# A change to a kernel

A Trainium2 kernel in raw Bass. Each change is traced through the code before it is run; then its result is given, and at the end why.

## The inputs

From the reference program:

~~~python
D_MODEL = 1024
BATCH = 1
SEQ = 512
DEPTH = 2
N_MEM = 256
N_EVEN = (DEPTH + 1) // 2
N_ODD = DEPTH // 2
ALPHA = (2.0 * DEPTH) ** 0.25
BETA = (8.0 * DEPTH) ** -0.25
LN_EPS = 1e-5
NEG = -1e30
POOL_WIDTH = D_MODEL // 2
POOL_WINDOWS = (2, 4, 8, 16)
POOL_GROUP = POOL_WIDTH // len(POOL_WINDOWS)
NSA_HEADS = 8
NSA_KV_HEADS = 2
NSA_HEAD_DIM = (D_MODEL // 2) // NSA_HEADS
NSA_GROUP = NSA_HEADS // NSA_KV_HEADS
CMP_BLOCK = 32
CMP_STRIDE = 16
SEL_BLOCK = 64
SEL_COUNT = 16
WINDOW = 512
Q_BLOCK = 128
N_BRANCH = 3
FORCE_SCORE = 1e4
ROPE_THETA = 500000.0
ROT_DIM = NSA_HEAD_DIM // 4
Q_WIDTH = NSA_HEADS * NSA_HEAD_DIM
KV_WIDTH = NSA_KV_HEADS * NSA_HEAD_DIM
GATE_WIDTH = NSA_HEADS * N_BRANCH
EVEN_SPLITS = (POOL_WIDTH, Q_WIDTH, GATE_WIDTH) + (KV_WIDTH,) * (2 * N_BRANCH)
EVEN_IN_WIDTH = sum(EVEN_SPLITS)
RNN_WIDTH = 1280
RNN_BLOCKS = 10
RNN_BLOCK_W = RNN_WIDTH // RNN_BLOCKS
CONV_WIDTH = 4
LRU_C = 8.0
X_HEADS = 4
X_HEAD_DIM = D_MODEL // X_HEADS
~~~

The reference program's inputs, by name, type and shape:

~~~text
x: float32 [1, 512, 1024]
mem: float32 [1, 256, 1024]
positions: int32 [1, 512]
e_w_in: float32 [1, 1024, 1816]
e_pool_w: float32 [1, 4, 128, 128]
e_pool_scale: float32 [1, 512]
e_cmp_pos_k: float32 [1, 32, 64]
e_cmp_pos_v: float32 [1, 32, 64]
e_cmp_wk: float32 [1, 2048, 64]
e_cmp_wv: float32 [1, 2048, 64]
e_w_out: float32 [1, 1024, 1024]
o_w_in: float32 [1, 1024, 2560]
o_conv_w: float32 [1, 4, 1280]
o_conv_b: float32 [1, 1280]
o_wa: float32 [1, 10, 128, 128]
o_ba: float32 [1, 1280]
o_wx: float32 [1, 10, 128, 128]
o_bx: float32 [1, 1280]
o_lambda: float32 [1, 1280]
o_w_out: float32 [1, 1280, 1024]
x_wq: float32 [2, 1024, 1024]
x_wkv: float32 [2, 1024, 2048]
x_wo: float32 [2, 1024, 1024]
f_w_up: float32 [2, 1024, 5632]
f_w_down: float32 [2, 2816, 1024]
ln_g: float32 [2, 3, 1024]
ln_b: float32 [2, 3, 1024]
~~~

## The kernel

This version passes the check below. Parts that the changes do not touch are left out, as marked.

~~~python
from contextlib import ExitStack
import numpy as np
import concourse.bass as bass
from concourse import mybir
F32 = mybir.dt.float32
F32R = mybir.dt.float32r
BF16 = mybir.dt.bfloat16
I32 = mybir.dt.int32
ALU = mybir.AluOpType
ACT = mybir.ActivationFunctionType
AX = mybir.AxisListType
P = 128
D = 1024
KT = D // P
SEQ = 512
TT = SEQ // P
MEM = 256
MT = MEM // P
DEPTH = 2
ALPHA = (2.0 * DEPTH) ** 0.25
EPS = 1e-5
NEG = -1e30
WINDOWS = (2, 4, 8, 16)
HEADS, KV_HEADS, HD = 8, 2, 64
# ... lines 25 to 38 left out
BANK = 512
RING = 4
C_ID = 0
# ... lines 42 to 44 left out
C_CMASK = C_INVF + HALF
C_ROWOK = C_CMASK + TT * 32
C_END = C_ROWOK + TT
V_POSK, V_POSV = 0, CMP_BLOCK
V_PSCALE = 2 * CMP_BLOCK
V_CONVW = V_PSCALE + 4
V_CONVB = V_CONVW + CONV * RT
V_BA = V_CONVB + RT
V_BX = V_BA + RT
# ... lines 54 to 59 left out
def shape_constants():
# ... lines 61 to 67 left out
    for t in range(TT):
        ends = np.arange(32) * CMP_STRIDE + CMP_BLOCK - 1
        tok = t * P + np.arange(P)
        c[:, C_CMASK + t * 32:C_CMASK + (t + 1) * 32] = np.where(ends[None, :] <= tok[:, None], 0.0, NEG)
        c[:, C_ROWOK + t] = tok >= CMP_BLOCK - 1
    return c
def plan_groups():
    g = [("x0", 0, 4, 4), ("x1", 0, 4, 4), ("small", 0, 1, 0)]
    g += [("ein0", KT, 4, 0), ("ein1", KT, 4, 0), ("ein2", KT, 4, 0), ("ein3", KT, 3, 0)]
    g += [("mix", 0, 4, 4), ("tq", 0, 4, 0), ("tk", 0, 4, 0), ("cmp", 0, 3, 0), ("tkc", 0, 2, 0)]
    g += [("attn", 0, 0, 0), ("to", 0, 4, 4)]
    g += [("eout0", KT, 0, 4), ("eout1", KT, 0, 4)]
    g += [("tm", 0, 4, 4)]
    g += [("k0_0", KT, 4, 0), ("k0_1", KT, 4, 0), ("v0_0", KT, 2, 0), ("v0_1", KT, 2, 0)]
    for l in range(DEPTH):
        if l:
            g += [("oin0", KT, 4, 0), ("oin1", KT, 4, 0), ("ra0", 0, 4, 0), ("ia0", 0, 4, 0)]
            g += [("oin2", KT, 4, 0), ("ra1", 0, 4, 0), ("ia1", 0, 4, 0)]
            g += [("oin3", KT, 4, 0), ("ra2", 0, 2, 0), ("ia2", 0, 2, 0), ("oin4", KT, 4, 0)]
            g += [("oout0", RT, 0, 4), ("oout1", RT, 0, 4)]
        g += [(f"ln{l}0_0", 0, 4, 4), (f"ln{l}0_1", 0, 4, 4)]
        g += [(f"q{l}_0", KT, 4, 0), (f"q{l}_1", KT, 4, 0), (f"xattn{l}", 0, 0, 0)]
        g += [(f"xo{l}_0", 0, 4, 4), (f"xo{l}_1", 0, 4, 4)]
# ... lines 91 to 100 left out
PLAN = plan_groups()
INDEX = {name: i for i, (name, _, _, _) in enumerate(PLAN)}
CHUNK0 = {name: sum(k for _, k, _, _ in PLAN[:i]) for name, i in INDEX.items()}
ACT_BEFORE = {name: sum(a for _, _, a, _ in PLAN[:i]) for name, i in INDEX.items()}
DVE_BEFORE = {name: sum(v for _, _, _, v in PLAN[:i]) for name, i in INDEX.items()}
ACT_AFTER = {name: ACT_BEFORE[name] + PLAN[i][2] for name, i in INDEX.items()}
DVE_AFTER = {name: DVE_BEFORE[name] + PLAN[i][3] for name, i in INDEX.items()}
# ... lines 108 to 116 left out
    qb, b, _, heads = UNITS[u]
    return [(kb, r) for kb in range(1 if b == "cmp" else qb + 1) for r in range(heads)]
PT_BEFORE = [sum((len(unit_blocks(v)) + 3) // 4 for v in range(u)) for u in range(len(UNITS) + 1)]
def hybrid_trunk(nc, a, out):
    ctx = ExitStack()
    with ctx:
# ... lines 123 to 130 left out
        x_res, _ = place("x_res", [P, TT, D], F32)
        fm_hi, _ = place("fm_hi", [P, KT, SEQ], F32R)
        fm_lo, _ = place("fm_lo", [P, KT, SEQ], F32R)
        w_raw, _ = place("w_raw", [P, RING, COLS], F32)
        w_hi, _ = place("w_hi", [P, RING, COLS], F32R)
        w_lo, _ = place("w_lo", [P, RING, COLS], F32R)
        k_mem, _ = place("k_mem", [P, KT, MEM], F32)
        v_mem, o_v = place("v_mem", [P, MT, D], F32)
        consts, _ = place("consts", [P, C_END], F32)
        chan, _ = place("chan", [P, V_END], F32)
        ident_b, _ = place("ident_b", [P, P], BF16)
        causal_b, _ = place("causal_b", [P, P], BF16)
        cmask_b, _ = place("cmask_b", [P, TT, 32], BF16)
        stats, _ = place("stats", [P, TT, 2, 6], F32)
        mv, _ = place("mv", [P, TT, 2], F32)
        lnc, _ = place("lnc", [P, 4, TT], F32)
        negmax, _ = place("negmax", [P, 2, HEADS], F32)
        rowsum, _ = place("rowsum", [P, 2, HEADS], F32)
        weight, _ = place("weight", [P, 2, HEADS], F32)
        gates, _ = place("gates", [P, TT, GATES], F32)
        kcT, _ = place("kcT", [P, KV_HEADS, NCMP], F32)
        vc_tok, _ = place("vc_tok", [NCMP, KV_HEADS * HD], F32)
        trig, _ = place("trig", [P, 2, TT + 1, HALF], F32)
        lru_c, _ = place("lru_c", [P, 2, RT], F32)
        ln_g, o_ln = place("ln_g", [P, D], F32)
        ln_b, _ = place("ln_b", [P, D], F32)
        cur[0] = o_ln + 10 * 2 * P * 4
        m0 = cur[0]
        mem_hi, _ = place("mem_hi", [P, KT, MEM], F32R)
        mem_lo, _ = place("mem_lo", [P, KT, MEM], F32R)
        G = cur[0]
# ... lines 162 to 183 left out
        mem_tok = at("mem_tok", [P, MT, D], F32, G)
# ... lines 185 to 196 left out
        R = m0
# ... lines 198 to 200 left out
        tm = at("tm", [P, 4, SEQ], F32, R + 16512 + 2 * 8192)
# ... lines 202 to 209 left out
        ps = ctx.enter_context(nc.psum_tensor("ps", [P, 8, BANK], F32))
        def sem(name):
            return ctx.enter_context(nc.semaphore(name))
        w_landed = [sem(f"w_landed{i}") for i in range(RING)]
        s_x = [sem(f"s_x{t}") for t in range(TT)]
        s_consts, s_mem, s_rows, s_pos = sem("s_consts"), sem("s_mem"), sem("s_rows"), sem("s_pos")
        s_cmpw, s_poolw, s_lnp, s_wgates, s_posb = sem("s_cmpw"), sem("s_poolw"), sem("s_lnp"), sem("s_wgates"), sem("s_posb")
        s_out = sem("s_out")
        w_rounded, w_split, w_used = sem("w_rounded"), sem("w_split"), sem("w_used")
        filled = sem("filled")
        evac_a, evac_d = sem("evac_a"), sem("evac_d")
        a_chain, d_chain = sem("a_chain"), sem("d_chain")
        tables_ready, cols_ready = sem("tables_ready"), sem("cols_ready")
        ang_ready, trig_ready = sem("ang_ready"), sem("trig_ready")
        pooled_ready, q_ready, kdup_ready, rawpos_ready = sem("pooled_ready"), sem("q_ready"), sem("kdup_ready"), sem("rawpos_ready")
        kcdup_ready = sem("kcdup_ready")
        scored, maxed, exped = sem("scored"), sem("maxed"), sem("exped")
        turned, pt_d, summed, pv_done, o_evac, o_ready = sem("turned"), sem("pt_d"), sem("summed"), sem("pv_done"), sem("o_evac"), sem("o_ready")
# ... lines 228 to 233 stand in the diff
        sp_ready, sp_exp, lru_ready, pads_ready, keep_ready = sem("sp_ready"), sem("sp_exp"), sem("lru_ready"), sem("pads_ready"), sem("keep_ready")
        block = ctx.enter_context(nc.Block())
        ident = consts[:, C_ID:C_ID + P]
        def chunk_sources():
            def rows(w, k, cols, n):
                return [(w[k * P:(k + 1) * P, cols:cols + n], 0, n)]
            for name, steps, _, _ in PLAN:
# ... lines 241 to 270 left out
        LANDS = [0] * RING
        LANDED = []
        for c, pieces in enumerate(CHUNKS):
            LANDS[c % RING] += 16 * len(pieces)
            LANDED.append(LANDS[c % RING])
# ... lines 276 to 282 stand in the diff
            sp.dma_start(consts[:, :], a["consts"]).then_inc(s_consts, 16)
            for t in range(TT):
                sp.dma_start(x_res[:, t, :], a["x"][0, t * P:(t + 1) * P, :]).then_inc(s_x[t], 16)
            sp.dma_start(pos_i[:, 0:TT], a["positions"][0].rearrange("(t p) -> p t", p=P),
                         allow_slow_non_contiguous=True).then_inc(s_pos, 16)
            sp.dma_start(pos_i[0:NCMP, TT:TT + 1],
                         a["positions"][0, CMP_BLOCK - 1:SEQ].rearrange("(n o) -> n o", o=1)[::CMP_STRIDE, :],
                         allow_slow_non_contiguous=True).then_inc(s_pos, 16)
            sp.dma_start(rows_posk[:, 0, :], a["e_cmp_pos_k"][0]).then_inc(s_rows, 16)
            sp.dma_start(rows_posk[:, 1, :], a["e_cmp_pos_k"][0]).then_inc(s_rows, 16)
            sp.dma_start(rows_posv[:, 0, :], a["e_cmp_pos_v"][0]).then_inc(s_rows, 16)
            sp.dma_start(rows_posv[:, 1, :], a["e_cmp_pos_v"][0]).then_inc(s_rows, 16)
            sp.dma_start(rows_ps[:, :], a["e_pool_scale"][0].rearrange("(g p) -> g p", p=P)).then_inc(s_rows, 16)
# ... lines 296 to 301 left out
            def weights(first, last):
                for c in range(first, last):
                    if c >= RING:
                        sp.wait_ge(w_split, c - RING + 1)
                    for src, o, n in CHUNKS[c]:
                        sp.dma_start(w_raw[:, c % RING, o:o + n], src).then_inc(w_landed[c % RING], 16)
            def ln_params(l, i):
                sp.dma_start(ln_g[:, :], a["ln_g"][l, i].partition_broadcast(P)).then_inc(s_lnp, 16)
                sp.dma_start(ln_b[:, :], a["ln_b"][l, i].partition_broadcast(P)).then_inc(s_lnp, 16)
            weights(0, CHUNK0["ein1"])
            for half in (0, 1):
                for n, name in enumerate(("e_cmp_wk", "e_cmp_wv")):
                    sp.dma_start(cmp_w[half * HD:(half + 1) * HD, n, :, :],
                                 a[name][0].rearrange("(l d) e -> d l e", d=HD)).then_inc(s_cmpw, 16)
            sp.dma_start(pool_w[:, :, :], a["e_pool_w"][0].rearrange("g c d -> c g d")).then_inc(s_poolw, 16)
            ln_params(0, 0)
            weights(CHUNK0["ein1"], CHUNK0["k0_0"])
# ... lines 319 to 331 stand in the diff
            weights(CHUNK0["oin1"], CHUNK0["oout0"])
# ... lines 333 to 346 stand in the diff
        def _(pool):
            for c in range(len(CHUNKS)):
                s, n = c % RING, WIDTH[c]
# ... lines 350 to 352 left out
        def group_filled(eng, name):
            if PLAN[INDEX[name]][1]:
                eng.wait_ge(w_used, CHUNK0[name] + PLAN[INDEX[name]][1])
            else:
                eng.wait_ge(filled, TURNED[name])
# ... lines 358 to 360 left out
        def bank(name, j):
            return ps[:, 4 * (INDEX[name] % 2) + j, :]
        def fm_target(tile_hi, name, j):
            t, k = 2 * int(name[-1] if name != "tm" else 0) + j // 2, 4 * (j % 2)
            return tile_hi[:, k:k + 4, t * P:(t + 1) * P]
        def quarter(p):
            return p.rearrange("p (k s) -> p k s", s=P)
        @block.tensor
        def _(pe):
            def begin(name):
                i = INDEX[name]
                if i >= 2:
                    before = PLAN[i - 2][0]
                    evacuated(before)
                return 4 * (i % 2)
            def evacuated(name):
                if ACT_AFTER[name]:
                    pe.wait_ge(evac_a, ACT_AFTER[name])
                if DVE_AFTER[name]:
                    pe.wait_ge(evac_d, DVE_AFTER[name])
# ... lines 381 to 388 left out
            def turn_tokens(name, tok, tiles):
                b0 = begin(name)
                for i, t in enumerate(tiles):
                    for k in range(KT):
                        last = turn(ps[:, b0 + 2 * i + k // 4, (k % 4) * P:(k % 4 + 1) * P], tok[:, t, k * P:(k + 1) * P])
                last.then_inc(filled, 1)
            fm = (fm_hi, fm_lo)
            mem = (mem_hi, mem_lo)
            def product(name, act, tokens, feature_major, col0=(0, P, 2 * P, 3 * P), ready=None, order=None):
                b0, steps = begin(name), PLAN[INDEX[name]][1]
                hi, lo = act
# ... lines 400 to 421 left out
            turn_tokens("x1", x_res, (2, 3))
            b0 = begin("small")
            pe.wait_ge(s_rows, 16 * (5 + CONV + 4))
            turn(ps[:, b0, V_POSK:V_POSK + CMP_BLOCK], rows_posk[:, :, :].rearrange("l a d -> l (a d)"), CMP_BLOCK)
            turn(ps[:, b0, V_POSV:V_POSV + CMP_BLOCK], rows_posv[:, :, :].rearrange("l a d -> l (a d)"), CMP_BLOCK)
            turn(ps[:, b0, V_PSCALE:V_PSCALE + 4], rows_ps[:, :], 4)
            turn(ps[:, b0, V_CONVW:V_END], rows_rg[:, :], V_END - V_CONVW).then_inc(filled, 1)
            evacuated("x1")
            product("ein0", fm, SEQ, True)
            product("ein1", fm, SEQ, False)
            product("ein2", fm, SEQ, False)
            product("ein3", fm, SEQ, True, (0, GATES, GATES + P))
            b0 = begin("mix")
            pe.wait_ge(s_poolw, 16)
            pe.wait_ge(pooled_ready, 4)
            for g in range(4):
                last = nc.tensor.matmul(ps[:, b0 + g, :], pool_w[:, g, :], pool_in[:, g, PAD:], start=True, stop=True)
            last.then_inc(filled, 1)
            b0 = begin("tq")
# ... lines 441 to 445 left out
            b0 = begin("tk")
# ... lines 447 to 453 left out
            b0 = begin("cmp")
# ... lines 455 to 466 left out
            b0 = begin("tkc")
# ... lines 468 to 473 left out
            def scores(u):
                qb, b, h0, heads = UNITS[u]
                b0 = 2 * (u % 2)
# ... lines 477 to 481 left out
                for hh in range(h0, h0 + heads):
                    half = slice((hh % 2) * HD, (hh % 2 + 1) * HD)
                    q, g, bank_ = qT[half, hh // 2, qb * P:(qb + 1) * P], hh // GROUP, b0 + hh % 2
                    if b == "cmp":
                        c0 = (hh // 2) * 32
                        last = nc.tensor.matmul(ps[:, bank_, c0:c0 + NCMP], q, kcT[half, g, :], start=False, stop=True,
                                                skip_group_check=True)
                    else:
                        n = (qb + 1) * P
                        nc.tensor.matmul(ps[:, bank_, :n], q, kT[half, BRANCHES.index(b), g, :n], start=True, stop=False,
                                         skip_group_check=True)
# ... lines 493 to 495 left out
            def turn_probs(u):
# ... lines 497 to 500 left out
                for j in range(0, len(blocks), 4):
# ... lines 502 to 504 left out
                    for jj, (kb, r) in enumerate(blocks[j:j + 4]):
                        p = probs_of(u, r)[:, kb * P:kb * P + n]
                        last = nc.tensor.matmul(ps[0:n, 4 + i % 2, jj * P:(jj + 1) * P], p, ident, start=True, stop=True,
                                                is_transpose=True if n == P else None)
# ... lines 509 to 535 left out
            b0 = 4 * (INDEX["to"] % 2)
            for t in range(TT):
                for k in range(4):
                    last = turn(ps[:, b0 + t, k * P:(k + 1) * P], o_tok[:, t, k * P:(k + 1) * P])
            last.then_inc(filled, 1)
            product("eout0", fm, SEQ, False, ready=lambda k: evacuated(("mix", "to")[k // 4]) if k % 4 == 0 else None)
            product("eout1", fm, SEQ, False)
            pe.wait_ge(s_mem, 16)
            turn_tokens("tm", mem_tok, (0, 1))
            evacuated("tm")
            product("k0_0", mem, MEM, True)
            product("k0_1", mem, MEM, True)
            product("v0_0", mem, MEM, False)
            product("v0_1", mem, MEM, False)
            for l in range(DEPTH):
                if l:
                    def recurrence_gates(n):
# ... lines 553 to 555 left out
                        for i, kind in enumerate(("ra", "ia")):
                            b0 = begin(f"{kind}{n}")
# ... lines 558 to 566 left out
                    product("oin3", fm, SEQ, True)
                    recurrence_gates(2)
                    product("oin4", fm, SEQ, True)
                    for n in (0, 1):
# ... lines 571 to 579 stand in the diff
                product(f"q{l}_1", fm, SEQ, True)
                evacuated(f"q{l}_1")
                def x_scores(u):
                    v = l * TT + u
# ... lines 584 to 606 left out
                for n in (0, 1):
                    b0 = 4 * (INDEX[f"xo{l}_{n}"] % 2)
# ... lines 609 to 623 left out
                product(f"dn{l}_0", (g_hi, g_lo), SEQ, False, ready=lambda k: pe.wait_ge(g_ready, l * FT + k + 1))
# ... lines 625 to 630 left out
        def _(act):
            chain = [0]
            def settle(ins):
                chain[0] += 1
                ins.then_inc(a_chain, 1)
                act.wait_ge(a_chain, chain[0])
            rounded = [0]
            def round_weights(last):
                for c in range(rounded[0], min(last, len(CHUNKS))):
                    s, n = c % RING, WIDTH[c]
                    act.wait_ge(w_landed[s], LANDED[c])
                    if c >= RING:
                        act.wait_ge(w_used, c - RING + 1)
                    nc.scalar.activation(w_hi[:, s, :n], w_raw[:, s, :n], ACT.Copy).then_inc(w_rounded, 1)
                rounded[0] = max(rounded[0], last)
            def round_on(n, name, step=None):
                limit = CHUNK0[name] + (PLAN[INDEX[name]][1] if step is None else step) + RING - 1
                round_weights(min(rounded[0] + n, limit))
            def filled_by(name):
                round_weights(CHUNK0[name] + PLAN[INDEX[name]][1] + RING - 1)
                group_filled(act, name)
# ... lines 652 to 658 stand in the diff
            nc.scalar.activation(chan[:, :], bank("small", 0)[:, 0:V_END], ACT.Copy).then_inc(evac_a, 1)
            act.wait_ge(ang_ready, 1)
            nc.scalar.activation(trig[:, 1, :, :].rearrange("p t f -> p (t f)"), ang[:, 0, :], ACT.Sin).then_inc(trig_ready, 1)
            nc.scalar.activation(trig[:, 0, :, :].rearrange("p t f -> p (t f)"), ang[:, 1, :], ACT.Sin).then_inc(trig_ready, 1)
            act.wait_ge(sp_ready, 1)
            nc.scalar.activation(lru_c[:, 1, :], lru_c[:, 0, :], ACT.Exp).then_inc(sp_exp, 1)
            act.wait_ge(pads_ready, 1)
            filled_by("ein0")
            for j in range(4):
                nc.scalar.activation(pool_in[:, j, PAD:], bank("ein0", j), ACT.Copy).then_inc(evac_a, 1)
            filled_by("ein1")
            for j in range(4):
                nc.scalar.activation(q_tok[:, j, :], bank("ein1", j), ACT.Copy, scale=HD ** -0.5).then_inc(evac_a, 1)
            filled_by("ein2")
            for j in range(4):
                nc.scalar.activation(kv_tok[:, j, :], bank("ein2", j), ACT.Copy).then_inc(evac_a, 1)
            filled_by("ein3")
            nc.scalar.activation(gateT[:, :], bank("ein3", 0)[0:GATES, :], ACT.Sigmoid).then_inc(evac_a, 1)
            for n in (0, 1):
                nc.scalar.activation(raw_cmp[:, n, :], bank("ein3", 1 + n), ACT.Copy).then_inc(evac_a, 1)
            filled_by("mix")
            for j in range(4):
                nc.scalar.activation(fm_hi[:, j, :], bank("mix", j), ACT.Copy,
                                     scale=chan[:, V_PSCALE + j:V_PSCALE + j + 1]).then_inc(evac_a, 1)
            filled_by("tq")
            for j in range(4):
                nc.scalar.activation(qT[:, j, :], bank("tq", j), ACT.Copy).then_inc(evac_a, 1)
            filled_by("tk")
            for j in range(4):
                nc.scalar.activation(kT[:, j // 2, j % 2, :], bank("tk", j), ACT.Copy).then_inc(evac_a, 1)
            filled_by("cmp")
            b0 = 4 * (INDEX["cmp"] % 2)
            cmp_banks = ps[0:NCMP, b0:b0 + 2, :]
            nc.scalar.activation(kc_tok[:, :, :], cmp_banks[:, :, 0:HD], ACT.Copy).then_inc(evac_a, 1)
            nc.scalar.activation(vc_tok[:, :].rearrange("n (g d) -> n g d", d=HD), cmp_banks[:, :, HD:2 * HD], ACT.Copy).then_inc(evac_a, 1)
            nc.scalar.activation(gates[:, :, :].rearrange("p t c -> p (t c)"), bank("cmp", 2)[:, 0:TT * GATES], ACT.Copy).then_inc(evac_a, 1)
            filled_by("tkc")
            for g in range(KV_HEADS):
                nc.scalar.activation(kcT[:, g, :], bank("tkc", g)[:, 0:NCMP], ACT.Copy).then_inc(evac_a, 1)
            def exps(u):
                qb, b, h0, heads = UNITS[u]
                act.wait_ge(maxed, u + 1)
                for r in range(heads):
                    hh = h0 + r
                    n, c0 = (NCMP, (hh // 2) * 32) if b == "cmp" else ((qb + 1) * P, 0)
                    last = nc.scalar.activation(probs_of(u, r)[:, :n], ps[:, 2 * (u % 2) + hh % 2, c0:c0 + n], ACT.Exp,
                                                bias=negmax[:, u % 2, r:r + 1], accum_out=rowsum[:, u % 2, r:r + 1])
                last.then_inc(exped, 1)
            for u in range(len(UNITS)):
                if u >= 2:
                    act.wait_ge(summed, u - 1)
                exps(u)
            filled_by("to")
            for t in range(TT):
                nc.scalar.activation(fm_hi[:, 4:8, t * P:(t + 1) * P], quarter(bank("to", t)), ACT.Copy).then_inc(evac_a, 1)
            turn_evac("tm", mem_hi)
            def keys_evac(l):
                for n in (0, 1):
                    filled_by(f"k{l}_{n}")
                    for j in range(4):
                        nc.scalar.activation(k_mem[:, 4 * n + j, :], bank(f"k{l}_{n}", j)[:, :MEM], ACT.Copy).then_inc(evac_a, 1)
            def values_evac(l):
                for n in (0, 1):
                    filled_by(f"v{l}_{n}")
                    for m in range(MT):
                        nc.scalar.activation(v_mem[:, m, 512 * n:512 * (n + 1)], bank(f"v{l}_{n}", m), ACT.Copy).then_inc(evac_a, 1)
            def norm(l, i, spread):
                v = 3 * l + i
# ... lines 727 to 746 stand in the diff
                    def gate_evac(n, meanwhile):
                        first, tiles, name = GATE_SETS[n]
                        if name != "oin2":
                            filled_by(name)
                        for j in range(tiles):
                            i = gates_done[0]
                            nc.scalar.activation(gg[:, :], bank(name, j), ACT.Gelu_apprx_tanh).then_inc(evac_a, 1)
                            act.wait_ge(gg_used, i + 1)
                            nc.scalar.activation(y_hi[:, first + j, :], h[:, first + j, :], ACT.Copy).then_inc(y_hi_ready, 1)
# ... lines 756 to 760 left out
                    def x_evac(n):
# ... lines 762 to 766 left out
                        for j in range(tiles):
                            nc.scalar.activation(x_pad[:, n % 2, j, CONV - 1:], bank(name, b + j), ACT.Copy).then_inc(evac_a, 1)
                    def lru(n, meanwhile):
# ... lines 770 to 774 left out
                        for j in range(tiles):
                            nc.scalar.activation(ra[:, j, :], bank(f"ra{n}", j), ACT.Sigmoid,
                                                 bias=chan[:, V_BA + first + j:V_BA + first + j + 1]).then_inc(evac_a, 1)
                        round_on(1, meanwhile)
                        group_filled(act, f"ia{n}")
                        for j in range(tiles):
                            nc.scalar.activation(ib[:, j, :], bank(f"ia{n}", j), ACT.Sigmoid,
                                                 bias=chan[:, V_BX + first + j:V_BX + first + j + 1]).then_inc(evac_a, 1)
# ... lines 783 to 789 left out
                        for j in range(tiles):
                            nc.scalar.activation(ra[:, j, :], ra[:, j, :], ACT.Exp,
                                                 scale=lru_c[:, 1, first + j:first + j + 1]).then_inc(ta_ready, 1)
                        for j in range(tiles):
                            round_on(1 + (j == 0), meanwhile)
                            act.wait_ge(m2_ready, done + j + 1)
                            nc.scalar.activation(tm[:, j, :], tm[:, j, :], ACT.Sqrt).then_inc(mult_ready, 1)
# ... lines 797 to 815 left out
                def x_exps(u):
# ... lines 817 to 820 left out
                    for r in range(X_HEADS):
                        c0 = (r % 2) * MEM
                        last = nc.scalar.activation(px[:, u % 2, r, :], ps[:, 2 * (u % 2) + r // 2, c0:c0 + MEM], ACT.Exp,
                                                    bias=negmax[:, u % 2, r:r + 1], accum_out=rowsum[:, u % 2, r:r + 1])
# ... lines 825 to 855 left out
        def _(dve):
            chain = [0]
            def settle(ins):
                chain[0] += 1
                ins.then_inc(d_chain, 1)
                dve.wait_ge(d_chain, chain[0])
            def low_part(lo, full, hi, done):
                nc.vector.tensor_tensor(lo, full, hi.bitcast(F32), ALU.subtract).then_inc(done, 1)
            def turn_evac(name, hi, lo):
                for j in range(4):
                    dve.wait_ge(evac_a, ACT_BEFORE[name] + j + 1)
                    low_part(fm_target(lo, name, j), quarter(bank(name, j)), fm_target(hi, name, j), evac_d)
            dve.wait_ge(s_consts, 16)
            nc.vector.tensor_copy(ident_b[:, :], consts[:, C_ID:C_ID + P]).then_inc(tables_ready, 1)
            nc.vector.tensor_copy(causal_b[:, :], consts[:, C_CAUSAL:C_CAUSAL + P]).then_inc(tables_ready, 1)
            nc.vector.tensor_copy(cmask_b[:, :, :].rearrange("p t n -> p (t n)"),
                                  consts[:, C_CMASK:C_CMASK + TT * 32]).then_inc(tables_ready, 1)
# ... lines 873 to 894 left out
            nc.vector.tensor_scalar(ang[:, 1, :], ang[:, 1, :], -1.0, np.pi / 2, ALU.mult, ALU.add).then_inc(ang_ready, 1)
# ... lines 896 to 908 left out
            settle(nc.vector.tensor_scalar(acc, w2, 1.0 / 17, 1.0 / 15, ALU.mult, ALU.add))
            for n in (13, 11, 9, 7, 5, 3, 1):
                settle(nc.vector.tensor_tensor(acc, acc, w2, ALU.mult))
                settle(nc.vector.tensor_scalar(acc, acc, 1.0 / n, None, ALU.add))
            settle(nc.vector.scalar_tensor_tensor(out=acc, in0=acc, scalar=2.0, in1=w, op0=ALU.mult, op1=ALU.mult))
            settle(nc.vector.tensor_scalar(z, lam, -1.0, 0.0, ALU.mult, ALU.max))
            settle(nc.vector.tensor_tensor(acc, acc, z, ALU.add))
            nc.vector.tensor_scalar(lru_c[:, 0, :], acc, 8.0, None, ALU.mult)
            nc.vector.tensor_scalar(lru_c[:, 1, :], acc, -8.0, None, ALU.mult).then_inc(lru_ready, 1)
            dve.wait_ge(lru_ready, 1)
            for g, win in enumerate(WINDOWS):
                dve.wait_ge(evac_a, ACT_BEFORE["ein0"] + g + 1)
                src, sh, n = pool_in[:, g, :], 1, 0
                while sh < win:
                    dst = pool_sum[:, n % 2, :]
                    settle(nc.vector.tensor_tensor(dst[:, PAD:], src[:, PAD:], src[:, PAD - sh:PAD + SEQ - sh], ALU.add))
                    src, sh, n = dst, 2 * sh, n + 1
                u = pool_in[:, g, :]
                settle(nc.vector.tensor_tensor(src[:, PAD:2 * PAD], src[:, PAD:2 * PAD],
                                               consts[:, C_PINV + g * PAD:C_PINV + (g + 1) * PAD], ALU.mult))
                settle(nc.vector.tensor_tensor(u[:, PAD:2 * PAD], src[:, PAD:2 * PAD], u[:, PAD:2 * PAD], ALU.subtract))
                nc.vector.scalar_tensor_tensor(out=u[:, 2 * PAD:], in0=src[:, 2 * PAD:], scalar=1.0 / win, in1=u[:, 2 * PAD:],
                                               op0=ALU.mult, op1=ALU.subtract).then_inc(pooled_ready, 1)
                dve.wait_ge(pooled_ready, g + 1)
            def rotate(x1, x2, cos, sin, tmp, done=None):
# ... lines 934 to 939 left out
                last = nc.vector.tensor_tensor(x2, x2, t0, ALU.add)
# ... lines 941 to 945 left out
            dve.wait_ge(evac_a, ACT_AFTER["ein1"])
# ... lines 947 to 951 left out
            dve.wait_ge(evac_a, ACT_AFTER["ein2"])
# ... lines 953 to 963 left out
            for n in (0, 1):
                dve.wait_ge(evac_a, ACT_BEFORE["ein3"] + 2 + n)
                for part in (0, 1):
                    c0 = (V_POSK, V_POSV)[n] + part * CMP_STRIDE
                    nc.vector.tensor_tensor(raw_pos[:, n, part, :].rearrange("p (b l) -> p b l", l=CMP_STRIDE),
                                            raw_cmp[:, n, :].rearrange("p (b l) -> p b l", l=CMP_STRIDE),
                                            chan[:, c0:c0 + CMP_STRIDE].unsqueeze(1).to_broadcast([P, SEQ // CMP_STRIDE, CMP_STRIDE]),
                                            ALU.add).then_inc(rawpos_ready, 1)
            for j in range(4):
                dve.wait_ge(evac_a, ACT_BEFORE["mix"] + j + 1)
                nc.vector.scalar_tensor_tensor(out=fm_lo[:, j, :], in0=bank("mix", j), scalar=chan[:, V_PSCALE + j:V_PSCALE + j + 1],
                                               in1=fm_hi[:, j, :].bitcast(F32), op0=ALU.mult, op1=ALU.subtract).then_inc(evac_d, 1)
# ... lines 976 to 996 left out
            for u, (qb, b, h0, heads) in enumerate(UNITS):
                n = NCMP if b == "cmp" else P
                blocks = unit_blocks(u)
                for j in range(0, len(blocks), 4):
                    i, m = PT_BEFORE[u] + j // 4, min(4, len(blocks) - j)
                    dve.wait_ge(turned, i + 1)
                    nc.vector.tensor_copy(probsT[0:n, u % 2, j:j + m, :].rearrange("p b q -> p (b q)"),
                                          ps[0:n, 4 + i % 2, 0:m * P]).then_inc(pt_d, 1)
# ... lines 1005 to 1007 left out
                nc.vector.reciprocal(wt, rowsum[:, u % 2, 0:heads]).then_inc(summed, 1)
# ... lines 1009 to 1016 left out
                dst = o_tok[:, qb, h0 * HD:(h0 + heads) * HD]
                if b == "cmp":
                    nc.vector.tensor_tensor(dst.rearrange("p (r d) -> p r d", d=HD), o, wb, ALU.mult).then_inc(o_evac, 1)
                    dve.wait_ge(o_evac, u + 1)
                else:
                    nc.vector.tensor_tensor(o_tmp[:, :].rearrange("p (r d) -> p r d", d=HD), o, wb, ALU.mult).then_inc(o_evac, 1)
                    dve.wait_ge(o_evac, u + 1)
                    added += 1
                    nc.vector.tensor_tensor(dst, dst, o_tmp[:, :], ALU.add).then_inc(o_ready, 1)
                    dve.wait_ge(o_ready, added)
# ... lines 1027 to 1067 stand in the diff
                    settle(nc.vector.tensor_copy(keep[:, :], posb[:, :]))
                    settle(nc.vector.tensor_scalar(keep[:, :], keep[:, :], 0.0, None, ALU.not_equal))
                    def conv(n):
                        first, tiles, name, b = RG_SETS[n]
# ... lines 1072 to 1082 left out
                    def lru(n):
# ... lines 1084 to 1086 left out
                        for j in range(tiles):
# ... lines 1088 to 1093 left out
                            nc.vector.scalar_tensor_tensor(out=tm[:, j, :], in0=gg[:, :], scalar=1.0, in1=tm[:, j, :],
                                                           op0=ALU.add, op1=ALU.mult).then_inc(m2_ready, 1)
                            dve.wait_ge(m2_ready, done + j + 1)
                        for j in range(tiles):
                            dve.wait_ge(mult_ready, done + j + 1)
                            settle(nc.vector.tensor_tensor(ib[:, j, :], ib[:, j, :], tm[:, j, :], ALU.mult))
                            nc.vector.tensor_tensor_scan(h[:, first + j, :], ra[:, j, :], ib[:, j, :], 0.0,
                                                         ALU.mult, ALU.add).then_inc(h_ready, 1)
                        dve.wait_ge(h_ready, done + tiles)
                    gates_done = [0]
                    def outputs(n):
                        first, tiles, name = GATE_SETS[n]
                        for j in range(tiles):
# ... lines 1107 to 1109 left out
                            nc.vector.tensor_tensor(hj, hj, gg[:, :], ALU.mult).then_inc(gg_used, 1)
# ... lines 1111 to 1115 left out
                    lru(0)
                    outputs(0)
                    conv(2)
                    lru(1)
# ... lines 1120 to 1126 stand in the diff
                    s = ps[:, 2 * (u % 2):2 * (u % 2) + 2, :].rearrange("p b (h m) -> p (b h) m", m=MEM)
                    nc.vector.tensor_reduce(negmax[:, u % 2, 0:X_HEADS], s, AX.X, ALU.max, negate=True).then_inc(x_maxed, 1)
                x_max(0)
                for u in range(TT):
# ... lines 1131 to 1138 left out
                    nc.vector.tensor_tensor(px[:, u % 2, :, :], px[:, u % 2, :, :], wt.unsqueeze(2).to_broadcast([P, X_HEADS, MEM]),
                                            ALU.mult).then_inc(x_scaled, 1)
                    dve.wait_ge(x_turned, MT * v + 1)
                    nc.vector.tensor_copy(pxT[:, 0, :, u * P:(u + 1) * P], quarter(ps[:, 4, :])).then_inc(xpt_d, 1)
                for n in (0, 1):
                    name = f"xo{l}_{n}"
# ... lines 1145 to 1151 stand in the diff
                    group_filled(dve, name)
                    for j in (0, 1):
                        i = l * FT + 2 * n + j
                        dve.wait_ge(evac_a, ACT_BEFORE[name] + j + 1)
                        if i >= 2:
                            dve.wait_ge(g_ready, i - 1)
                            dve.wait_ge(g_hi_ready, i - 1)
                        nc.vector.tensor_tensor(gf[:, j, :], silu[:, j, :], bank(name, 2 + j), ALU.mult).then_inc(evac_d, 1)
                    for j in (0, 1):
# ... lines 1161 to 1167 stand in the diff
          "o_w_out", "x_wq", "x_wkv", "x_wo", "f_w_up", "f_w_down", "ln_g", "ln_b"]
def kernel(**inputs):
    import concourse.bacc as bacc
# ... lines 1171 to 1181 left out
~~~

## The check

Each version is built for the chip and then run in the instruction-level simulator with its race detector on. The run must end, and the outputs must be finite and agree with the reference within bounds. A version can fail by a data race, a semaphore race, a deadlock, NaN or inf, wrong values, a read of memory that it has not written, or a refusal by the build. The simulator fills memory that was never written with NaN and refuses most reads of bytes that still belong to an earlier tile.

## Change 1, to the kernel above

~~~diff
--- before.py
+++ after.py
@@ -228,6 +228,7 @@
         x_scored, x_maxed, x_exped, x_scaled = sem("x_scored"), sem("x_maxed"), sem("x_exped"), sem("x_scaled")
         x_turned, xpt_d, xpt_a = sem("x_turned"), sem("xpt_d"), sem("xpt_a")
         ln_var, ln_sd, ln_coef, ln_norm, x_ready = sem("ln_var"), sem("ln_sd"), sem("ln_coef"), sem("ln_norm"), sem("x_ready")
+        tile_turned, x_whole = sem("tile_turned"), sem("x_whole")
         g_hi_ready, g_ready = sem("g_hi_ready"), sem("g_ready")
         conv_ready, ta_ready, m2_ready, mult_ready, h_ready = sem("conv_ready"), sem("ta_ready"), sem("m2_ready"), sem("mult_ready"), sem("h_ready")
         gg_used, y_hi_ready, y_ready = sem("gg_used"), sem("y_hi_ready"), sem("y_ready")
@@ -276,7 +277,7 @@
         WIDTH = [sum(n for _, _, n in pieces) for pieces in CHUNKS]
         TURNED = {}
         for name, steps, na, nd in PLAN:
-            if steps == 0 and "attn" not in name:
+            if steps == 0 and "attn" not in name and name[:2] != "ln":
                 TURNED[name] = len(TURNED) + 1
         @block.sync
         def _(sp):
@@ -319,13 +320,13 @@
             sp.wait_ge(evac_d, DVE_AFTER["to"])
             sp.dma_start(mem_tok[:, :, :], a["mem"][0].rearrange("(t p) d -> p t d", p=P)).then_inc(s_mem, 16)
             weights(CHUNK0["k0_0"], CHUNK0["q0_1"])
-            sp.wait_ge(x_ready, TT * 1)
+            sp.wait_ge(x_whole, TT * 1)
             ln_params(0, 1)
             weights(CHUNK0["q0_1"], CHUNK0["up0_1"])
-            sp.wait_ge(x_ready, TT * 2)
+            sp.wait_ge(x_whole, TT * 2)
             ln_params(0, 2)
             weights(CHUNK0["up0_1"], CHUNK0["oin1"])
-            sp.wait_ge(x_ready, TT * 3)
+            sp.wait_ge(x_whole, TT * 3)
             sp.dma_start(w_gates[:, 0, :, :], a["o_wa"][0].rearrange("h i j -> i h j")).then_inc(s_wgates, 16)
             sp.dma_start(w_gates[:, 1, :, :], a["o_wx"][0].rearrange("h i j -> i h j")).then_inc(s_wgates, 16)
             sp.dma_start(posb[:, :], a["positions"][0].partition_broadcast(P)).then_inc(s_posb, 16)
@@ -333,14 +334,14 @@
             sp.wait_ge(filled, TURNED["ia2"])
             ln_params(1, 0)
             weights(CHUNK0["oout0"], CHUNK0["q1_1"])
-            sp.wait_ge(x_ready, TT * 4)
+            sp.wait_ge(x_whole, TT * 4)
             ln_params(1, 1)
             weights(CHUNK0["q1_1"], CHUNK0["up1_1"])
-            sp.wait_ge(x_ready, TT * 5)
+            sp.wait_ge(x_whole, TT * 5)
             ln_params(1, 2)
             weights(CHUNK0["up1_1"], len(CHUNKS))
             for t in range(TT):
-                sp.wait_ge(x_ready, TT * 5 + t + 1)
+                sp.wait_ge(x_whole, TT * 5 + t + 1)
                 sp.dma_start(out[0, t * P:(t + 1) * P, :], x_res[:, t, :]).then_inc(s_out, 16)
             sp.wait_ge(s_out, 16 * TT)
         @block.gpsimd
@@ -571,9 +572,20 @@
                         product(f"oout{n}", (y_hi, y_lo), SEQ, False, order=Y_ORDER,
                                 ready=None if n else lambda k: pe.wait_ge(y_ready, k + 1))
                 def turn_normed(i):
-                    for n in (0, 1):
-                        pe.wait_ge(x_ready, TT * (3 * l + i) + 2 * n + 2)
-                        turn_tokens(f"ln{l}{i}_{n}", x_res, (2 * n, 2 * n + 1))
+                    v = 3 * l + i
+                    pe.wait_ge(s_lnp, 32 * (v + 1))
+                    ones = consts[0:1, C_ROWOK + 1:C_ROWOK + 2].to_broadcast([1, P])
+                    for t in range(TT):
+                        if t % 2 == 0:
+                            b0 = begin(f"ln{l}{i}_{t // 2}")
+                        pe.wait_ge(x_ready, TT * v + t + 1)
+                        for k in range(KT):
+                            dst = ps[:, b0 + 2 * (t % 2) + k // 4, (k % 4) * P:(k % 4 + 1) * P]
+                            nc.tensor.matmul(dst, x_res[:, t, k * P:(k + 1) * P], ident, start=True, stop=False,
+                                             is_transpose=True, skip_group_check=True)
+                            last = nc.tensor.matmul(dst, ln_b[0:1, k * P:(k + 1) * P], ones, start=False, stop=True,
+                                                    skip_group_check=True)
+                        last.then_inc(tile_turned, 1)
                     evacuated(f"ln{l}{i}_1")
                 turn_normed(0)
                 product(f"q{l}_0", fm, SEQ, True)
@@ -652,7 +664,9 @@
             def turn_evac(name, hi):
                 filled_by(name)
                 for j in range(4):
-                    nc.scalar.activation(fm_target(hi, name, j), quarter(bank(name, j)), ACT.Copy).then_inc(evac_a, 1)
+                    copy_turned(name, hi, j)
+            def copy_turned(name, hi, j):
+                nc.scalar.activation(fm_target(hi, name, j), quarter(bank(name, j)), ACT.Copy).then_inc(evac_a, 1)
             turn_evac("x0", fm_hi)
             turn_evac("x1", fm_hi)
             filled_by("small")
@@ -727,20 +741,26 @@
                 last = (("eout1", "oout1")[l], f"wo{l}_1", f"dn{l}_1")[i]
                 round_weights(CHUNK0[last] + PLAN[INDEX[last]][1] + RING - 1)
                 if spread:
-                    round_weights(rounded[0] + 5)
-                act.wait_ge(ln_var, v + 1)
-                nc.scalar.activation(lnc[:, 1, :], lnc[:, 0, :], ACT.Sqrt).then_inc(ln_sd, 1)
-                if spread:
-                    round_weights(rounded[0] + 1)
-                act.wait_ge(ln_coef, v + 1)
-                for t in range(TT):
-                    if spread and t:
+                    round_weights(rounded[0] + 4)
+                settle(nc.scalar.activation(lnc[:, 1, 0:1], consts[:, C_ROWOK + 1:C_ROWOK + 2], ACT.Sqrt))
+                for p in (0, 1):
+                    act.wait_ge(ln_var, 2 * v + p + 1)
+                    nc.scalar.activation(lnc[:, 1, 2 * p:2 * p + 2], lnc[:, 0, 2 * p:2 * p + 2], ACT.Sqrt).then_inc(ln_sd, 1)
+                    if spread:
                         round_weights(rounded[0] + 1)
-                    nc.scalar.activation(x_res[:, t, :], x_res[:, t, :], ACT.Identity, scale=lnc[:, 2, t:t + 1],
-                                         bias=lnc[:, 3, t:t + 1]).then_inc(ln_norm, 1)
+                    act.wait_ge(ln_coef, 2 * v + p + 1)
+                    for t in (2 * p, 2 * p + 1):
+                        nc.scalar.activation(x_res[:, t, :], x_res[:, t, :], ACT.Identity, scale=lnc[:, 2, t:t + 1],
+                                             bias=lnc[:, 3, t:t + 1]).then_inc(ln_norm, 1)
+                        if spread:
+                            round_weights(rounded[0] + 1)
             def norm_turned(l, i):
-                turn_evac(f"ln{l}{i}_0", fm_hi)
-                turn_evac(f"ln{l}{i}_1", fm_hi)
+                for n in (0, 1):
+                    name = f"ln{l}{i}_{n}"
+                    round_weights(CHUNK0[name] + RING - 1)
+                    for j in range(4):
+                        act.wait_ge(tile_turned, TT * (3 * l + i) + 2 * n + j // 2 + 1)
+                        copy_turned(name, fm_hi, j)
             for l in range(DEPTH):
                 if l:
                     gates_done = [0]
@@ -1027,41 +1047,72 @@
             for t in range(TT):
                 dve.wait_ge(evac_a, ACT_BEFORE["to"] + t + 1)
                 low_part(fm_lo[:, 4:8, t * P:(t + 1) * P], quarter(bank("to", t)), fm_hi[:, 4:8, t * P:(t + 1) * P], evac_d)
-            def residual(names):
-                for n, name in enumerate(names):
-                    group_filled(dve, name)
+            def add_residual(n, name, t):
+                xs = x_res[:, t, 512 * n:512 * (n + 1)]
+                dve.wait_ge(x_whole, whole[0])
+                nc.vector.scalar_tensor_tensor(out=xs, in0=xs, scalar=ALPHA, in1=bank(name, t), op0=ALU.mult,
+                                               op1=ALU.add).then_inc(evac_d, 1)
+            def half_stats(n, name, t):
+                dve.wait_ge(evac_d, DVE_BEFORE[name] + t + 1)
+                return nc.vector.bn_stats(stats[:, t, n, :], x_res[:, t, 512 * n:512 * (n + 1)])
+            whole = [0]
+            def norm(l, i, names, meanwhile=None):
+                v = 3 * l + i
+                group_filled(dve, names[0])
+                for t in range(TT):
+                    add_residual(0, names[0], t)
+                for t in range(TT):
+                    half_stats(0, names[0], t)
+                group_filled(dve, names[1])
+                def variances(p):
+                    for t in (2 * p, 2 * p + 1):
+                        last = half_stats(1, names[1], t)
+                    settle(last)
+                    for t in (2 * p, 2 * p + 1):
+                        last = nc.vector.bn_aggr(mv[:, t, :], stats[:, t, :, :].rearrange("p a b -> p (a b)"))
+                    settle(last)
+                    nc.vector.tensor_scalar(lnc[:, 0, 2 * p:2 * p + 2], mv[:, 2 * p:2 * p + 2, 1], EPS, None,
+                                            ALU.add).then_inc(ln_var, 1)
+                def coefficients(p):
+                    c = slice(2 * p, 2 * p + 2)
+                    dve.wait_ge(ln_sd, 2 * v + p + 1)
+                    settle(nc.vector.reciprocal(lnc[:, 2, c], lnc[:, 1, c]))
+                    nc.vector.scalar_tensor_tensor(out=lnc[:, 3, c], in0=mv[:, c, 0], scalar=-1.0, in1=lnc[:, 2, c],
+                                                   op0=ALU.mult, op1=ALU.mult).then_inc(ln_coef, 1)
+                def gain(t):
+                    dve.wait_ge(ln_norm, TT * v + t + 1)
+                    nc.vector.tensor_tensor(x_res[:, t, :], x_res[:, t, :], ln_g[:, :], ALU.mult).then_inc(x_ready, 1)
+                def bias(t):
+                    nc.vector.tensor_tensor(x_res[:, t, :], x_res[:, t, :], ln_b[:, :], ALU.add).then_inc(x_whole, 1)
+                add_residual(1, names[1], 0)
+                add_residual(1, names[1], 1)
+                variances(0)
+                add_residual(1, names[1], 2)
+                coefficients(0)
+                add_residual(1, names[1], 3)
+                if meanwhile:
+                    meanwhile()
+                variances(1)
+                dve.wait_ge(s_lnp, 32 * (v + 1))
+                gain(0)
+                coefficients(1)
+                if (l, i) == (DEPTH - 1, 2):
                     for t in range(TT):
-                        xs = x_res[:, t, 512 * n:512 * (n + 1)]
-                        nc.vector.scalar_tensor_tensor(out=xs, in0=xs, scalar=ALPHA, in1=bank(name, t), op0=ALU.mult,
-                                                       op1=ALU.add).then_inc(evac_d, 1)
-            def norm(l, i, names):
-                v = 3 * l + i
-                for t in range(TT):
-                    for n in (0, 1):
-                        dve.wait_ge(evac_d, DVE_BEFORE[names[n]] + t + 1)
-                        last = nc.vector.bn_stats(stats[:, t, n, :], x_res[:, t, 512 * n:512 * (n + 1)])
-                settle(last)
-                for t in range(TT):
-                    last = nc.vector.bn_aggr(mv[:, t, :], stats[:, t, :, :].rearrange("p a b -> p (a b)"))
-                settle(last)
-                nc.vector.tensor_scalar(lnc[:, 0, :], mv[:, :, 1], EPS, None, ALU.add).then_inc(ln_var, 1)
-                dve.wait_ge(ln_sd, v + 1)
-                settle(nc.vector.reciprocal(lnc[:, 2, :], lnc[:, 1, :]))
-                nc.vector.scalar_tensor_tensor(out=lnc[:, 3, :], in0=mv[:, :, 0], scalar=-1.0, in1=lnc[:, 2, :],
-                                               op0=ALU.mult, op1=ALU.mult).then_inc(ln_coef, 1)
-                dve.wait_ge(s_lnp, 32 * (v + 1))
-                for t in range(TT):
-                    dve.wait_ge(ln_norm, TT * v + t + 1)
-                    settle(nc.vector.tensor_tensor(x_res[:, t, :], x_res[:, t, :], ln_g[:, :], ALU.mult))
-                    nc.vector.tensor_tensor(x_res[:, t, :], x_res[:, t, :], ln_b[:, :], ALU.add).then_inc(x_ready, 1)
-                if (l, i) != (DEPTH - 1, 2):
+                        if t:
+                            gain(t)
+                        dve.wait_ge(x_ready, TT * v + t + 1)
+                        bias(t)
+                else:
+                    for t in range(1, TT):
+                        gain(t)
                     turn_evac(f"ln{l}{i}_0", fm_hi, fm_lo)
                     turn_evac(f"ln{l}{i}_1", fm_hi, fm_lo)
+                    for t in range(TT):
+                        bias(t)
+                whole[0] += TT
             for l in range(DEPTH):
                 if l == 0:
-                    residual(("eout0", "eout1"))
-                    turn_evac("tm", mem_hi, mem_lo)
-                    norm(0, 0, ("eout0", "eout1"))
+                    norm(0, 0, ("eout0", "eout1"), lambda: turn_evac("tm", mem_hi, mem_lo))
                 if l:
                     nc.vector.memset(x_pad[:, :, :, 0:CONV - 1].rearrange("p i j c -> p (i j) c"), 0.0).then_inc(pads_ready, 1)
                     dve.wait_ge(s_posb, 16)
@@ -1120,7 +1171,6 @@
                     outputs(1)
                     lru(2)
                     outputs(2)
-                    residual(("oout0", "oout1"))
                     norm(1, 0, ("oout0", "oout1"))
                 def x_max(u):
                     dve.wait_ge(x_scored, l * TT + u + 1)
@@ -1145,7 +1195,6 @@
                     for j in range(4):
                         dve.wait_ge(evac_a, ACT_BEFORE[name] + j + 1)
                         low_part(fm_lo[:, 4 * n + j, :], bank(name, j), fm_hi[:, 4 * n + j, :], evac_d)
-                residual((f"wo{l}_0", f"wo{l}_1"))
                 norm(l, 1, (f"wo{l}_0", f"wo{l}_1"))
                 for n in range(FT // 2):
                     name = f"up{l}_{n}"
@@ -1161,7 +1210,6 @@
                         i = l * FT + 2 * n + j
                         dve.wait_ge(g_hi_ready, i + 1)
                         low_part(g_lo[:, 2 * n + j, :], gf[:, j, :], g_hi[:, 2 * n + j, :], g_ready)
-                residual((f"dn{l}_0", f"dn{l}_1"))
                 norm(l, 2, (f"dn{l}_0", f"dn{l}_1"))
 INPUTS = ["x", "mem", "positions", "e_w_in", "e_pool_w", "e_pool_scale", "e_cmp_pos_k", "e_cmp_pos_v", "e_cmp_wk",
           "e_cmp_wv", "e_w_out", "o_w_in", "o_conv_w", "o_conv_b", "o_wa", "o_ba", "o_wx", "o_bx", "o_lambda",
~~~

### Trace

1. The diff in order.
 - Two semaphores are added, `tile_turned` and `x_whole`.
 - `TURNED` drops the `ln` groups.
 - The sync queue's `x_ready` waits become `x_whole` waits.
 - PE `turn_normed` issues 8 fp32 transposes plus 8 one-row bias matmuls per token tile, and increments `tile_turned` per tile.
 - ACT factors out `copy_turned`. Its `norm` works in two halves, with `round_weights(rounded[0] + 4)` first and a dummy Sqrt. `norm_turned` waits on `tile_turned`.
 - DVE merges `residual` into `norm`, splits the statistics into halves, separates gain from bias, and passes the `tm` evacuation as `meanwhile`.

2. `TURNED`. The test `name[:2] != "ln"` removes exactly the groups whose transposes no longer increment `filled`. Later numbers, such as `TURNED["ia2"]`, drop by the same amount. ACT's `norm_turned` no longer calls `filled_by` for these names, but keeps `round_weights(CHUNK0[name] + RING - 1)`, which is the same limit because steps is 0. This is consistent.

3. `x_whole` on the sync queue. Could `ln_params` overwrite `ln_b` while PE still reads it? In the non-final norms, `bias(t)` follows both `turn_evac` calls. Those wait for all eight ACT copies, and the copies wait for `tile_turned` up to TT*v+4. Every PE read of `ln_b` and `x_res` therefore ends before the first bias add, and `x_whole` comes after it. Gains are covered by the same path, since PE waited on `x_ready`. In the final norm `dve.wait_ge(x_ready, TT * v + t + 1)` orders bias after gain. The suspicion closes.

4. Operands of the bias matmul. The stationary operand is `ln_b[0:1, 128 columns]` and the moving operand is [1,128] from column `C_ROWOK + 1`. Row 0 of that column is token 128, and 128 >= 31 gives 1.0. The output is [128 features, 128 tokens], each row holding its feature's bias. Both operands start at partition 0 and are fp32. PE waits `s_lnp >= 32 * (v + 1)`, which is 32 for v=0 and 160 for v=4. Loads are gated one norm at a time, so only the two proper DMAs can supply the count.

5. Accumulation. Does the second matmul add? The Trainium skill's PSUM page says that an fp32 transpose sets the written bits, unlike the bf16 and fp8 cases. So `start=True` on the transpose clears the bank's bits and sets its own 128 columns, and the `start=False` matmul then adds. At k=1 the clear removes the bits of columns 0 to 127 but not their data, and that slice needs no further addition. The values come out right.

6. Banks and counts. Tile 0 uses b0 and b0+1, and tile 1 uses b0+2 and b0+3. After the first `tile_turned`, ACT reads banks `j=0,1` while PE writes the other two. For v=0, n=1, j=2 the wait is 0+2+1+1=4, which is tile 3. For v=4 the last wait is 20. DVE reads bank j only after ACT's copy of it. There is no conflict here.

7. Halved statistics. ACT waits for `ln_var` 2v+1 and sends `ln_sd` 2v+1. DVE's `coefficients(0)` sends `ln_coef` 2v+1, ACT normalises tiles 0 and 1, and then waits for `ln_var` 2v+2. DVE issues `variances(1)` before `gain(0)`, so no cycle arises among these alone. The statistics of tiles 0 and 1 are settled before ACT overwrites them. The dummy Sqrt writes `lnc[:, 1, 0:1]`, whose previous reader finished before the earlier `ln_coef`, and ACT settles it. `add_residual` waits on `x_whole` at 4 for v=1, after the biases.

8. The moved `tm` evacuation. Before, DVE ran `residual`, then `turn_evac("tm", ...)`, then `norm`. Now, inside `norm(0, 0)`, the order is eight `add_residual` calls with `variances(0)` and `coefficients(0)` between them, then `meanwhile()`. The `evac_d` order is eout0, eout1, tm, so the counts agree with the plan. But `coefficients(0)` begins with `dve.wait_ge(ln_sd, 1)`, so the tm evacuation now depends on ACT's first real Sqrt. Does ACT reach that Sqrt without the tm evacuation?

9. PE side. After eout1 PE runs `turn_tokens("tm", ...)`, `evacuated("tm")`, `product("k0_0", ...)`. `evacuated("tm")` waits `evac_d >= DVE_AFTER["tm"]`, so no k0_0 weight chunk is consumed before DVE's `meanwhile`.

10. ACT side. Let E be `CHUNK0["k0_0"]`, the end of eout1's chunks. `norm(0, 0)` first rounds up to E+3, meaning chunks through E+2, and the wait for E+2 is `w_used >= E-1`. With `spread`, `round_weights(rounded[0] + 4)` goes on through chunk E+6.
 - Chunk E+3 needs `w_used >= E`, met by eout1.
 - Chunk E+4 needs E+1, one chunk of k0_0 used.
 - Chunk E+6 needs E+3, three chunks of k0_0 used.
 ACT halts at chunk E+4, before the Sqrt and its `ln_sd`.

11. The loop of waits under `spread` is: ACT waits on `w_used` from PE's k0_0; PE waits on `evac_d` for tm from DVE; DVE waits on `ln_sd` from ACT. Nothing else increments any of them. In the old order DVE evacuated tm before asking for `ln_sd`, so even `+ 5` could proceed.

12. Does `norm(0, 0)` run with `spread`, and where is it called on ACT? The call lies in the left-out lines. Two printed facts bear on it. Rounding 9 chunks past the limit needs independent PE products between residual and transposes, and the plan shows k0_0 to v0_1 exactly there for (0, 0). The old total of 9 reached chunk E+11 and needed `w_used` E+8, exactly k0_0's eight steps. If ACT instead ran `keys_evac(0)` before the norm, it would wait for k0_0 itself, and the same cycle would close. Only a call before `keys_evac(0)` with `spread` false escapes.

13. Weighing. Bias folding, bank use, semaphore counts and buffer reuse hold up. The serious fault is the tm evacuation moved behind `ln_sd`. With either likely ACT arrangement it halts ACT, PE and DVE on every schedule, before any output. The unseen call leaves some room for a pass. The forecast is a deadlock in the first layer norm.

Verdict before the run: it deadlocks (chance of passing: 24 in 100).

### Result

The version deadlocked.

~~~text
DeadlockException: Deadlock detected!
simulate(): machine quiescent with 30 timeline(s) still parked — deadlock:
  core 0 I-10802: parked on SemWait { wait: SyncWait { sync_type: semaphore, id: 120, ant_name: Some("w_used"), wait_mode: sem_ge_imm, wait_value: Some(49), wait_reg: None }, receive_overhead_ns: 8 }
  core 0 I-13599: parked on SemWait { wait: SyncWait { sync_type: semaphore, id: 152, ant_name: Some("ln_sd"), wait_mode: sem_ge_imm, wait_value: Some(1), wait_reg: None }, receive_overhead_ns: 7 }
  core 0 I-1461: parked on SemWait { wait: SyncWait { sync_type: semaphore, id: 118, ant_name: Some("w_rounded"), wait_mode: sem_ge_imm, wait_value: Some(53), wait_reg: None }, receive_overhead_ns: 35 }
[cut]
~~~

## Trying a fix

Steps 8 to 11 found this. `w_used` 49 is ACT at chunk 52, E+4 with E = 48. `ln_sd` 1 is DVE in `coefficients(0)`, ahead of `meanwhile()`. `w_rounded` 53 awaits chunk 52. The list of parked waits is cut. The tm evacuation must precede `coefficients(0)`.

~~~diff
--- before.py
+++ after.py
@@ -1089,8 +1089,8 @@
                 variances(0)
                 add_residual(1, names[1], 2)
-                coefficients(0)
                 add_residual(1, names[1], 3)
                 if meanwhile:
                     meanwhile()
+                coefficients(0)
                 variances(1)
                 dve.wait_ge(s_lnp, 32 * (v + 1))
~~~

All eight residual adds still precede tm, so `evac_d` keeps its order, and k0_0 can use chunks before DVE waits on `ln_sd`. ACT's spread now totals ten chunks: the last, E+12, needs `w_used` E+9, the first step of k0_1, whose banks tm has freed. Left-out calls and the bias matmuls, which the deadlock kept from running, remain the risk. A pass is more likely than not. Chance of passing: 77 in 100.

The patched version passed the check.

The run confirms that evacuating tm before `coefficients(0)` cures the fault, and that nothing hidden behind it fails the check; the patched version was not run on a chip. The total of ten chunks guesses that the left-out call sets `spread`. The patch orders a little more than the fault asks: `coefficients(0)` now follows the last residual add in every norm, though only `norm(0, 0)` has a callback.

## Why change 1 failed

The deciding rule comes from the code: DVE must not wait for an `ln_sd` ahead of its own work that ACT needs before it can send that `ln_sd`. The message shows ACT and DVE parked at these two waits; PE's wait on `evac_d` is not among the printed lines and is read from the code. Before the change, `turn_evac("tm", mem_hi, mem_lo)` ran ahead of `norm`, so PE was freed before DVE asked for `ln_sd`. A chip (not run) would hang too: the Trainium skill's page on debugging hangs lists unsatisfiable semaphore waits.

The trace in hindsight. The forecast was right, and steps 8 to 11 decided it.

Step 12 rested on the left-out call of ACT's `norm(0, 0)`. The deadlock rules out the harmless arrangement, but does not show which of the other two is real: `filled_by("k0_0")` in `keys_evac(0)` would park at the same count. The pass of the patched version does not settle that either, since the moved evacuation frees both.

The closures in steps 3 to 7 were not tested by the first run, which stopped in the first norm. The patched version keeps those lines, apart from the place of `coefficients(0)`, and its pass agrees with them.

To carry over. When an evacuation is moved behind a wait on another engine, follow what that engine must finish first, including weight prefetch that runs ahead into later products, and check that none of it needs the moved evacuation.
